# A change to a kernel

A Trainium2 kernel in raw Bass. Each change is traced through the code before it is run; then its result is given, and at the end why.

## The inputs

From the reference program:

~~~python
D_MODEL = 1024
BATCH = 1
SEQ = 512
DEPTH = 2
DEC_BATCH = 1
DEC_SEQ = 32
PAST_LEN = 256
CHUNK = 64
Q_BLOCK = 128
N_HEADS = 8
HEAD_DIM = 64
V_DIM = 2 * HEAD_DIM
ATTN_QK = N_HEADS * HEAD_DIM
ATTN_V = N_HEADS * V_DIM
D_LRU = D_MODEL
LRU_BLOCKS = 16
LRU_BW = D_LRU // LRU_BLOCKS
CONV_W = 4
LRU_C = 8.0
D_FF = 4 * D_MODEL
EPS = 1e-6
NEG = -1e30
IN_SIZES = (ATTN_QK, ATTN_QK, ATTN_QK, ATTN_QK, ATTN_V, D_LRU, D_LRU, D_MODEL, D_MODEL)
D_IN = 4 * ATTN_QK + ATTN_V + 2 * D_LRU + 2 * D_MODEL
kernel_name = "hybrid_diffattn_rglru_streaming_step"
_drawn_inputs = setup_inputs
def setup_inputs(seed: int = 0) -> dict:
    key = jax.random.key(seed)
    ks = jax.random.split(key, 32)
    f32 = jnp.float32
    nrm = lambda k, s, sc: jax.random.normal(k, s, f32) * sc
    gain = lambda k, s: 1.0 + 0.05 * jax.random.normal(k, s, f32)
    u = jax.random.uniform(ks[20], (DEPTH, D_LRU), f32, 0.9, 0.999)
    a_base = u ** (1.0 / LRU_C)
    lru_lambda = jnp.log(a_base) - jnp.log1p(-a_base)
    return {
        'x_prompt': nrm(ks[0], (BATCH, SEQ, D_MODEL), 1.0),
        'x_sample': nrm(ks[1], (DEC_BATCH, DEC_SEQ, D_MODEL), 1.0),
        'cache_k': nrm(ks[2], (DEPTH, DEC_BATCH, PAST_LEN, 2 * N_HEADS, HEAD_DIM), 1.0),
        'cache_v': nrm(ks[3], (DEPTH, DEC_BATCH, PAST_LEN, N_HEADS, V_DIM), 1.0),
        'state_conv': nrm(ks[4], (DEPTH, DEC_BATCH, CONV_W - 1, D_LRU), 1.0),
        'state_lru': nrm(ks[5], (DEPTH, DEC_BATCH, D_LRU), 0.5),
        'w_in': nrm(ks[6], (DEPTH, D_MODEL, D_IN), D_MODEL ** -0.5),
        'lambda_q1': nrm(ks[7], (DEPTH, HEAD_DIM), 0.1),
        'lambda_k1': nrm(ks[8], (DEPTH, HEAD_DIM), 0.1),
        'lambda_q2': nrm(ks[9], (DEPTH, HEAD_DIM), 0.1),
        'lambda_k2': nrm(ks[10], (DEPTH, HEAD_DIM), 0.1),
        'g_sub': gain(ks[11], (DEPTH, V_DIM)),
        'conv_w': nrm(ks[12], (DEPTH, CONV_W, D_LRU), CONV_W ** -0.5),
        'conv_b': nrm(ks[13], (DEPTH, D_LRU), 0.01),
        'w_rg': nrm(ks[14], (DEPTH, LRU_BLOCKS, LRU_BW, LRU_BW), LRU_BW ** -0.5),
        'b_rg': nrm(ks[15], (DEPTH, D_LRU), 0.01),
        'w_ig': nrm(ks[16], (DEPTH, LRU_BLOCKS, LRU_BW, LRU_BW), LRU_BW ** -0.5),
        'b_ig': nrm(ks[17], (DEPTH, D_LRU), 0.01),
        'lru_lambda': lru_lambda,
        'w_branch_attn': nrm(ks[18], (DEPTH, ATTN_V, D_MODEL), ATTN_V ** -0.5),
        'w_branch_lru': nrm(ks[19], (DEPTH, D_LRU, D_MODEL), D_LRU ** -0.5),
        'w_out': nrm(ks[21], (DEPTH, D_MODEL, D_MODEL), D_MODEL ** -0.5),
        'w_up': nrm(ks[22], (DEPTH, D_MODEL, D_FF), D_MODEL ** -0.5),
        'w_down': nrm(ks[23], (DEPTH, D_FF, D_MODEL), D_FF ** -0.5),
        'g_mix_pre': gain(ks[24], (DEPTH, D_MODEL)),
        'g_mix_post': gain(ks[25], (DEPTH, D_MODEL)),
        'g_mlp_pre': gain(ks[26], (DEPTH, D_MODEL)),
        'g_mlp_post': gain(ks[27], (DEPTH, D_MODEL)),
    }
def setup_inputs(seed=0):
    import zlib
    import numpy as np
    out = dict(_drawn_inputs(seed))
    spreads = {}
    factors = {'lambda_q2': 3.328, 'b_rg': 29.665, 'b_ig': 8.0}
    for name, (base, spread) in spreads.items():
        noise = np.random.default_rng([zlib.crc32(name.encode()), seed]).standard_normal(out[name].shape)
        drawn = base * np.exp(spread * noise) if base else spread * noise
        out[name] = __import__('jax').numpy.asarray(drawn.astype(out[name].dtype))
    for name, factor in factors.items():
        out[name] = (out[name] * factor).astype(out[name].dtype)
    return out
~~~

## The kernel

This version passes the check below. Parts that the changes do not touch are left out, as marked.

~~~python
import math
from contextlib import ExitStack
import concourse.bass as bass
from concourse import mybir
P = 128
ALU = mybir.AluOpType
ACT = mybir.ActivationFunctionType
F32 = mybir.dt.float32
F32R = mybir.dt.float32r
EPS = 1e-6
NHEAD = 8
HD = 64
# ... lines 13 to 15 left out
KT = 8
NS = 32
NP_ = 512
NT = NS + NP_
# ... lines 20 to 26 left out
WR = 4
TL = 144
T_GB, T_WA, T_WL, T_WO, T_MLP = 48, 56, 64, 72, 80
# ... lines 30 to 34 left out
def need(eng, sem, value, first=False):
    if first or isinstance(value, int) and value <= 0:
# ... lines 37 to 48 stand in the diff
        base = (nc.sbuf_base + 31) // 32 * 32
        arena = {}
        def at(name, shape, dt, offset):
            size = 4
            for s in shape[1:]:
                size *= s
            assert offset + size <= nc.sbuf_usable_end, (name, offset + size)
            arena[name] = (offset, size)
            return nc.alloc_sbuf_tensor_at(name, shape, dt, offset=offset)
# ... lines 58 to 68 left out
        def sem(name):
            return ctx.enter_context(nc.semaphore(name))
        TILE = NT * 4
        X = sb("X", [P, KT, NT])
        W_RAW_AT = room(WR * KT * P * 4)
        w_raw = at("w_raw", [P, WR, KT, P], F32, W_RAW_AT)
        w_lo = at("w_lo", [P, WR, KT, P], F32R, W_RAW_AT)
        W_HI_AT = room(2 * KT * P * 4)
        S_AT = room(14336)
        w_hi = at("w_hi", [P, 5, KT, P], F32R, W_HI_AT)
# ... lines 79 to 123 left out
        o_hi = at("o_hi", [P, KT, NT], F32R, V_AT)
        Y = at("Y", [P, KT, NT], F32, V_AT)
# ... lines 126 to 130 left out
        sq_o = at("sq_o", [P, NT], F32, S_AT + 9216)
        rr_end = at("rr_end", [P, NT], F32, S_AT + 9216 + TILE)
        R_AT = room(7 * 552 * 4)
        U = at("U", [P, 2, 552], F32, R_AT)
        o_ = R_AT + 2 * 552 * 4
# ... lines 136 to 146 stand in the diff
        lprod = at("lprod", [P, HD], F32, BIG + 7 * 4096)
        lsc = at("lsc", [P, 8, KT * 2], F32, BIG + 7 * 4096 + 256)
        y_out = at("y_out", [P, 5, 2, 512], F32, BIG)
# ... lines 150 to 156 stand in the diff
        lambda_chain, param_chain = sem("lambda_chain"), sem("param_chain")
        x_turned, par_turned, par_step, lam_step, lam_act = map(
            sem, ("x_turned", "par_turned", "par_step", "lam_step", "lam_act"))
        h_hi_ready, h_lo_ready, x_squared, x_summed, x_ssq, x_rs = map(
            sem, ("h_hi_ready", "h_lo_ready", "x_squared", "x_summed", "x_ssq", "x_rs"))
        y_squared, y_summed, y_ssq, y_rs, y_scaled, x_new = map(
            sem, ("y_squared", "y_summed", "y_ssq", "y_rs", "y_scaled", "x_new"))
        half_done, half_evacuated, first_halves_out, xsq_ready = map(
            sem, ("half_done", "half_evacuated", "first_halves_out", "xsq_ready"))
        rs_turned, rs_tok_ready = sem("rs_turned"), sem("rs_tok_ready")
        qk_hi_ready, qk_lo_ready, k_turned, k_staged = map(sem, ("qk_hi_ready", "qk_lo_ready", "k_turned", "k_staged"))
        v_bank_done, v_hi_ready, v_lo_ready = sem("v_bank_done"), sem("v_hi_ready"), sem("v_lo_ready")
        stored = [sem("stored0"), sem("stored1")]
        v_stored = sem("v_stored")
        past_landed, past_turned, pk_hi_ready, pk_lo_ready, pv_hi_ready, pv_lo_ready = map(
            sem, ("past_landed", "past_turned", "pk_hi_ready", "pk_lo_ready", "pv_hi_ready", "pv_lo_ready"))
        bias_ready, scores_done, biased, max_ready, exp_done, norm_step, p_ready = map(
            sem, ("bias_ready", "scores_done", "biased", "max_ready", "exp_done", "norm_step", "p_ready"))
        p_turned, pt_hi_ready, pt_lo_ready, pv_done, o_placed = map(
            sem, ("p_turned", "pt_hi_ready", "pt_lo_ready", "pv_done", "o_placed"))
        o_squared, o_ssq, o_rs, o_normed, o_hi_ready, o_lo_ready = map(
            sem, ("o_squared", "o_ssq", "o_rs", "o_normed", "o_hi_ready", "o_lo_ready"))
        wg_zero, wg_landed, hist_ready, conv_first, conv_step, gates_done, lru_act, lru_step = map(
            sem, ("wg_zero", "wg_landed", "hist_ready", "conv_first", "conv_step", "gates_done", "lru_act", "lru_step"))
        gelu_done, ga_done, gb_done, l_hi_ready, l_lo_ready, b_scaled, m_hi_ready, m_lo_ready = map(
            sem, ("gelu_done", "ga_done", "gb_done", "l_hi_ready", "l_lo_ready", "b_scaled", "m_hi_ready", "m_lo_ready"))
        relu2_done, u_hi_ready, u_lo_ready, f_scaled = map(sem, ("relu2_done", "u_hi_ready", "u_lo_ready", "f_scaled"))
        f_gained, half_trio = sem("f_gained"), sem("half_trio")
        out_turned, last_turned, last_placed, out_stored = map(sem, ("out_turned", "last_turned", "last_placed", "out_stored"))
        out_placed, out_placed_dve = sem("out_placed"), sem("out_placed_dve")
        last_stored = sem("last_stored")
        def own_wait(eng):
            eng.nop(nofuse=True)
        def out_bank(grp, half):
            if grp in (1, 2):
                return PX[:, 2, :] if (grp, half) == (1, 0) else PJ[:, 1, 0, :] if (grp, half) == (1, 1) else PX[:, 3 * half, :]
# ... lines 193 to 210 stand in the diff
            return 0 if S == 0 else KT + 10 * (S - 1)
# ... lines 212 to 231 left out
        def columns(name, l, block):
            return A[name].rearrange("l (k p) (b n) -> l b p k n", p=P, n=P)[l, block]
        def pair_source(l, p, j):
            return columns("w_in", l, 4 * j + p if j < 4 else 16 + 8 * ((j - 4) // 2) + 2 * p + j % 2)
# ... lines 236 to 241 left out
        def _(sp):
            sp.dma_start(x_in[0:NS, 0, :], A["x_sample"][0]).then_inc(x_landed, 16)
# ... lines 244 to 274 stand in the diff
                need(sp, out_placed_dve, g - 2)
                to = out["y_sample"][0] if g == 0 else out["y_prompt"][0, P * (g - 1):P * g, :]
                sp.dma_start(to, y_out[0:NS if g == 0 else P, g, :, :].rearrange("p a b -> p (a b)")).then_inc(out_stored, 16)
            sp.wait_ge(out_stored, 16 * 5)
        @block.gpsimd
        def _(pool):
# ... lines 281 to 338 left out
            for l in range(DEPTH):
                for p in range(4):
# ... lines 341 to 345 left out
                    for i in range(4):
                        pool.wait_ge(qk_hi_ready, 4 * g + i + 1)
                        pool.tensor_tensor(qk_lo[:, i, :], T[:, i % 2, :], qk_hi[:, i, :].bitcast(F32), ALU.subtract).then_inc(qk_lo_ready, 1)
# ... lines 349 to 356 left out
                with pool.Fori(0, KT) as i:
                    pool.wait_ge(m_hi_ready, KT * l + i + 1)
                    own_wait(pool)
                    pool.tensor_tensor(m_lo[:, i, :], GB[:, i, :], m_hi[:, i, :].bitcast(F32), ALU.subtract).then_inc(m_lo_ready, 1)
                for c in range(2):
                    with pool.Fori(0, 4) as r:
                        for j in range(4):
# ... lines 364 to 366 left out
                            pool.tensor_tensor(u_lo[:, i, :], T[:, j % 2, :], u_hi[:, i, :].bitcast(F32), ALU.subtract).then_inc(u_lo_ready, 1)
# ... lines 368 to 378 left out
        def _(pe):
# ... lines 380 to 384 left out
            def tile_in(n):
                pe.wait_ge(w_lo_ready, n.value + 1)
            def gemm(n, src, k0, buf, free, first=True, end=True, ks=range(KT), waits=None):
                if ks[0] == 0:
                    tile_in(n)
                    need(pe, evacuated, free)
# ... lines 391 to 397 stand in the diff
                                           start=first and k == 0 and a + b == 0, stop=end and k == KT - 1 and a == 1)
                if ks[-1] == KT - 1:
                    mm.then_inc(tile_done, 1)
# ... lines 401 to 407 stand in the diff
            def half_sum(bank, src, start=True, stop=True):
                return pe.matmul(PX[:, bank, 0:src.shape[-1]], ones[:], src, start=start, stop=stop)
            def x_sums(l, h, ks):
# ... lines 411 to 413 left out
                if ks[-1] == KT - 1:
                    mm.then_inc(x_ssq, 1)
            def y_half_sum(l, s, h):
                pe.wait_ge(y_summed, sums(l, s) + ((7, 9) if s == 0 else (7, 8))[h])
                half_sum(h, acc_y[:, HC[h]]).then_inc(y_ssq, 1)
            def trio(S, tiles):
                l = S // 2
                n, n1, n2 = tiles
                for h in range(2):
                    for k in range(KT):
# ... lines 424 to 429 left out
                        if h == 1 and k == KT - 1:
                            mm.then_inc(tile_done, 1)
# ... lines 432 to 440 left out
                        if k == KT - 1:
                            mm.then_inc(tile_done if h == 1 else half_trio, 1)
                        if h == 0 and k == 4:
                            tile_in(n2)
                        later = range(2 * k - 8, 2 * k - 6) if h == 0 else (k,)
                        if h == 1 or k >= 4:
                            mm = half_gemm(n2, H, 0, trio_bank(2, h), h, later)
                        if h == 1 and k == KT - 1:
                            mm.then_inc(tile_done, 1)
# ... lines 450 to 584 left out
            def down_four(l, c, r):
                first = isinstance(r, int)
                for j in range(4):
                    n = mlp_tile(l, c, 16 + 4 * r, j)
                    half, fresh = j % 2, first and j < 2
                    gemm(n, (u_hi, u_lo), 8 * half, j // 2, (n.value - 1 if fresh else n.value - 2) if half == 0 else 0,
                         first=half == 0, end=half == 1,
                         waits=(u_lo_ready, 16 * (2 * l + c) + 8 * half + 1) if fresh else None)
            def down_end(l):
# ... lines 594 to 605 left out
                half_gemm(n, U_, 0, trio_bank(1, 1), 1, range(6, 8), end=False).then_inc(tile_done, 1)
                half_gemm(n1, U_, 8, trio_bank(1, 1), 1, range(KT), first=False).then_inc(tile_done, 1)
# ... lines 608 to 613 left out
            for k in range(KT):
                need(pe, x_new, k - 1)
# ... lines 616 to 623 left out
                        mm = pe.transpose(o, x_in[:, grp, P * k:P * k + P], ident[:])
# ... lines 625 to 631 stand in the diff
                    if p == 0:
# ... lines 633 to 665 left out
                    for j in range(12):
                        i = pair_tile(l, p, 6 + j // 2)
                        gemm(i, H, 0, i.slot % 2, i.value - 1, ks=range(4 * (j % 2), 4 * (j % 2) + 4))
# ... lines 669 to 672 left out
                        if j >= 2:
# ... lines 674 to 680 stand in the diff
                        pe.wait_ge(o_placed, 10 * (g + 1))
# ... lines 682 to 690 left out
                for first, src, ready in ((T_WA, (o_hi, o_lo), o_lo_ready), (T_WL, (l_hi, l_lo), l_lo_ready)):
                    with pe.Fori(0, KT // 4) as r:
                        for j in range(4):
                            n = mixer_tile(l, first, r, j)
# ... lines 695 to 708 left out
                half_gemm(n, M, 0, trio_bank(0, 1), 1, range(4, 8)).then_inc(tile_done, 1)
                half_gemm(n1, M, 0, trio_bank(1, 1), 1, range(KT)).then_inc(tile_done, 1)
                trio(2 * l + 1, [mlp_tile(l, 0, 0, j) for j in range(3)])
                fourth(2 * l + 1, mlp_tile(l, 0, 0, 3))
                for c in range(2):
# ... lines 714 to 717 left out
                    if c == 0:
                        pe.wait_ge(x_summed, 7 * l + 7)
                        ones_sum(acc_x).then_inc(x_ssq, 1)
# ... lines 721 to 725 left out
            pe.wait_ge(lru_step, 12 * 8 * DEPTH)
# ... lines 727 to 738 left out
                    mm.then_inc(out_turned, 1)
# ... lines 740 to 748 stand in the diff
                l = S // 2
                act.wait_ge(x_new, CHUNKS[c][-1] + 1 if S == 0 else x_count(S) + 5 * h + c + 1)
                for k in CHUNKS[c]:
                    act.activation(h_hi[:, k, HC[h]], X[:, k, HC[h]], ACT.Copy, scale=gain(l, k, R_MPRE if S % 2 else R_GPRE)).then_inc(h_hi_ready, 1)
# ... lines 753 to 768 left out
            def x_square(l, k):
# ... lines 770 to 772 left out
                else:
                    if k > 2:
                        act.wait_ge(x_summed, 7 * l + k - 2)
                    act.activation(sq[:, k % 2, :], X[:, k, :], ACT.Square).then_inc(x_squared, 1)
            def mix_out(l, i, h=None):
# ... lines 778 to 780 left out
                else:
                    act.wait_ge(tile_done, n.value + 1)
# ... lines 783 to 787 left out
                if h is None:
                    act.activation(halves(to), proj(n), ACT.Square, scale=0.5).then_inc(y_squared, 1)
                    act.activation(halves(Y[:, i, :]), proj(n), ACT.Copy, scale=gain(l, i, R_GPOST)).then_inc(evacuated, 1)
# ... lines 791 to 879 left out
            def gate_a(l, p, u):
                act.wait_ge(evacuated, TL * l + 12 * p + 10 + u + 1)
                act.activation(GA[:, 2 * p + u, :], T[:, u, :], ACT.Tanh, scale=0.5).then_inc(ga_done, 1)
            def conv_start(l, p, u):
                g2 = 2 * (4 * l + p) + u
                f = 2 * p + u
                act.wait_ge(evacuated, TL * l + 12 * p + 6 + u + 1)
# ... lines 887 to 901 left out
            def lru_root(l, p, u):
                g2 = 2 * (4 * l + p) + u
                act.wait_ge(lru_step, 12 * g2 + 2)
                act.activation(tm[:], tm[:], ACT.Sqrt, scale=-1.0).then_inc(lru_act, 1)
            def sub_square(l, p, u):
# ... lines 907 to 909 left out
                need(act, o_ssq, g2, first=p + u == 0)
                act.activation(sq_o[:], O[:, 2 * p + u, :], ACT.Square).then_inc(o_squared, 1)
            def sub_log(l, p, u):
                g2 = 2 * (4 * l + p) + u
                act.wait_ge(o_ssq, g2 + 1)
                need(act, o_normed, g2, first=p + u == 0)
# ... lines 916 to 920 left out
            def up_four(l, c, r):
# ... lines 922 to 929 stand in the diff
                    if not isinstance(r, int):
                        own_wait(act)
                    act.activation(u_hi[:, i, :], T[:, j % 2, :], ACT.Copy).then_inc(u_hi_ready, 1)
# ... lines 933 to 935 left out
            def down_four(l, c, r):
                for m in range(2):
                    for half in range(2):
                        split_hi(mlp_tile(l, c, 16 + 4 * r, 2 * m + half) + 1)
                    if c == 1:
                        f_square(l, 2 * r + m)
            def down_end(l):
                split_hi(mlp_tile(l, 1, 28, 1))
# ... lines 944 to 962 left out
            for k in range(KT):
                act.wait_ge(x_turned, k + 1)
                c = NS + 2 * P
                act.activation(X[:, k, 0:c], PJ[:, k % 2, 0, 0:c], ACT.Copy)
                act.activation(X[:, k, c:NT], PJ[:, k % 2, 1, 0:2 * P], ACT.Copy).then_inc(x_new, 1)
            act.wait_ge(par_step, 1)
            load_table(ACT.Ln)
            for i in range(WR):
                split_hi(pair_tile(0, 0, i))
# ... lines 972 to 974 left out
                    x_chunk_square(h, c)
# ... lines 976 to 988 stand in the diff
                            lru_root(l, p - 1, 0)
# ... lines 990 to 1017 left out
                    for j in range(12):
                        if j % 2 == 0:
                            split_hi(pair_tile(l, p, 7 + j // 2))
# ... lines 1021 to 1029 left out
                        if j == 11:
                            gate_a(l, p, 0)
# ... lines 1032 to 1040 stand in the diff
                        lru_root(l, 3, 0)
# ... lines 1042 to 1048 left out
                    act.activation(GB[:, i, :], T[:, i % 2, :], ACT.Tanh, scale=0.5).then_inc(gb_done, 1)
# ... lines 1050 to 1055 stand in the diff
                    if i == 6:
                        sub_log(l, 3, 1)
                        sub_exp(l, 3, 1)
                    for f in o_turns[i]:
                        act.wait_ge(o_normed, 8 * l + f + 1)
                        act.activation(o_hi[:, f, :], O[:, f, :], ACT.Copy).then_inc(o_hi_ready, 1)
# ... lines 1062 to 1068 stand in the diff
                        own_wait(act)
                        act.activation(l_hi[:, i, :], L[:, i, :], ACT.Copy).then_inc(l_hi_ready, 1)
# ... lines 1071 to 1087 stand in the diff
                split_hi(mlp_tile(l, 0, 0, 1))
                mix_out(l, 7, 0)
                renew(l, 0)
                for c in range(2):
                    up_four(l, c, 0)
# ... lines 1093 to 1103 stand in the diff
                        for r in range(3):
                            down_four(l, c, r)
# ... lines 1106 to 1113 left out
            act.activation(last_t[:], PX[:, 3, 0:P], ACT.Copy).then_inc(last_placed, 1)
            for grp in range(5):
                nr = NS if grp == 0 else P
                for half in range(2 if grp < 3 else 1):
                    act.wait_ge(out_turned, 2 * grp + half + 1)
                    act.activation(y_out[0:nr, grp, half, :], out_bank(grp, half)[0:nr, :], ACT.Copy).then_inc(out_placed, 1)
        @block.vector
# ... lines 1121 to 1127 stand in the diff
                    dve.wait_ge(h_hi_ready, 16 * S + 8 * h + k + 1)
                    dve.scalar_tensor_tensor(out=h_lo[:, k, HC[h]], in0=X[:, k, HC[h]], scalar=gain(l, k, R_MPRE if S % 2 else R_GPRE),
                                             in1=h_hi[:, k, HC[h]].bitcast(F32), op0=ALU.mult, op1=ALU.subtract).then_inc(h_lo_ready, 1)
            def x_sum(l, k):
                if k > 0:
# ... lines 1133 to 1135 left out
                    dve.tensor_tensor(acc_x[:], acc_x[:], sq[:, k % 2, :], ALU.add).then_inc(x_summed, 1)
            def y_sum(l, s, t, c=slice(0, NT)):
# ... lines 1138 to 1140 left out
                dve.tensor_tensor(acc_y[:, c], acc_y[:, c], sq[:, t % 2, c], ALU.add).then_inc(y_summed, 1)
# ... lines 1142 to 1314 left out
            def p_split(l, p, s):
# ... lines 1316 to 1318 left out
                dve.tensor_tensor(pt_lo[:, 0:nk, 0:w], PX[:, 2, 0:P * nk].rearrange("p (k c) -> p k c", c=P)[:, :, 0:w],
                                  pt_hi[:, 0:nk, 0:w].bitcast(F32), ALU.subtract).then_inc(pt_lo_ready, 1)
            def past_lo(l, p):
                dve.wait_ge(pk_hi_ready, 4 * l + p + 1)
                dve.tensor_tensor(pk_lo[:], PX[:, 2, :].rearrange("p (m c) -> p m c", m=2), pk_hi[:].bitcast(F32), ALU.subtract).then_inc(pk_lo_ready, 1)
# ... lines 1324 to 1331 left out
            def lru_a(l, p, u):
# ... lines 1333 to 1335 left out
                dve.tensor_tensor(tm[:], aa[:], aa[:], ALU.mult).then_inc(lru_step, 1)
                dve.wait_ge(lru_act, 5 * g2 + 4)
                dve.wait_ge(lru_step, 12 * g2 + 1)
                dve.scalar_tensor_tensor(out=tm[:], in0=tm[:], scalar=1.0, in1=tr[:], op0=ALU.add, op1=ALU.mult).then_inc(lru_step, 1)
                dve.scalar_tensor_tensor(out=ti[:], in0=ti[:], scalar=1.0, in1=uc[:], op0=ALU.add, op1=ALU.mult).then_inc(lru_step, 1)
            def lru_b(l, p, u):
                g2, f = 2 * (4 * l + p) + u, 2 * p + u
                dve.wait_ge(lru_act, 5 * g2 + 5)
                dve.wait_ge(lru_step, 12 * g2 + 3)
                dve.scalar_tensor_tensor(out=ti[:], in0=ti[:], scalar=0.5, in1=tm[:], op0=ALU.mult, op1=ALU.mult).then_inc(lru_step, 1)
                dve.wait_ge(lru_step, 12 * g2 + 4)
                dve.tensor_tensor_scan(tm[:, 0:NS], aa[:, 0:NS], ti[:, 0:NS], gain(l, f, R_SL), ALU.mult, ALU.add).then_inc(lru_step, 1)
                dve.tensor_tensor_scan(tm[:, PR:PR + NP_], aa[:, PR:PR + NP_], ti[:, PR:PR + NP_], 0.0, ALU.mult, ALU.add).then_inc(lru_step, 1)
                dve.wait_ge(gelu_done, g2 + 1)
                dve.wait_ge(lru_step, 12 * g2 + 6)
                dve.tensor_tensor(L[:, f, 0:NS], L[:, f, 0:NS], tm[:, 0:NS], ALU.mult).then_inc(lru_step, 1)
                dve.tensor_tensor(L[:, f, NS:NT], L[:, f, NS:NT], tm[:, PR:PR + NP_], ALU.mult).then_inc(lru_step, 1)
                dve.tensor_copy(last[:, l, 0:3, f], U[:, u, 547:550]).then_inc(lru_step, 1)
                dve.tensor_copy(last[:, l, 3:6, f], U[:, u, NS:NS + 3]).then_inc(lru_step, 1)
                dve.tensor_copy(last[:, l, 6:7, f], tm[:, PR + NP_ - 1:PR + NP_]).then_inc(lru_step, 1)
                dve.tensor_copy(last[:, l, 7:8, f], tm[:, NS - 1:NS]).then_inc(lru_step, 1)
# ... lines 1357 to 1361 left out
            def up_four(l, c, r):
# ... lines 1363 to 1370 stand in the diff
                        if first:
# ... lines 1372 to 1378 left out
            def f_tile(l, m):
                n = mlp_tile(l, 1, 16 + 2 * m - 2 * (m % 2), 2 * (m % 2))
                dve.wait_ge(tile_done, n.value + 2)
# ... lines 1382 to 1387 left out
                dve.tensor_tensor(Y[:, m, :], Y[:, m, :], r2q[:], ALU.mult).then_inc(f_scaled, 1)
            def down_four(l, c, r):
                for j in range(2):
                    m, n = 2 * r + j, mlp_tile(l, c, 16 + 4 * r, 2 * j)
                    for half in range(2):
                        split_lo(n + (half + 1))
                    if c == 0:
                        dve.wait_ge(tile_done, n.value + 2)
                        for half in range(2):
                            cl = slice(HT * half, HT * half + HT)
                            if not isinstance(r, int) and half == 0:
                                own_wait(dve)
                            dve.tensor_copy(Y[:, m, cl], PJ[:, j, half, 0:HT]).then_inc(evacuated, 1)
                    else:
                        f_tile(l, m)
                        if m > 1:
                            y_sum(l, 1, m - 1)
# ... lines 1405 to 1474 left out
            for l in range(DEPTH):
                link(dve.tensor_tensor(neg_lam[:, l:l + 1], lsc[:, 7, 2 * l + 1:2 * l + 2], lsc[:, 7, 2 * l:2 * l + 1], ALU.subtract))
                link(dve.tensor_scalar(neg_lam[:, l:l + 1], neg_lam[:, l:l + 1], -lam_init[l], None, ALU.add))
            split_lo(pair_tile(0, 0, 0))
            split_lo(pair_tile(0, 0, 1))
            for c in range(5):
                h_rest(0, 0, c)
            split_lo(pair_tile(0, 0, 2))
            for c in range(5):
                h_rest(0, 1, c)
# ... lines 1485 to 1491 stand in the diff
                            split_lo(pair_tile(l, p, i + 1 if i < 4 else 6))
                        if i == 3 and p > 0:
                            split_lo(pair_tile(l, p, 5))
                        if i == 2 and p > 0:
                            lru_a(l, p - 1, 0)
# ... lines 1497 to 1506 stand in the diff
                            dve.tensor_copy(rs_tok[:], PX[:, 0, 0:10].rearrange("p (g c) -> p g c", c=2)[:, :, 0]).then_inc(rs_tok_ready, 1)
# ... lines 1508 to 1525 left out
                    for j in range(12):
# ... lines 1527 to 1544 left out
                        if j >= 10:
# ... lines 1546 to 1554 stand in the diff
                        dve.wait_ge(ga_done, 2 * (4 * l + 3) + i + 1)
                    else:
                        dve.wait_ge(gb_done, 8 * l + i - 1)
                    times_rs(T[:, i % 2, :], n)
                    if i == 3:
                        conv(l, 3, 1)
                        lru_b(l, 3, 0)
                        sub_norm(l, 3, 0)
# ... lines 1563 to 1567 left out
                    for f in o_turns[i]:
                        dve.wait_ge(o_hi_ready, 8 * l + f + 1)
                        dve.tensor_tensor(o_lo[:, f, :], O[:, f, :], o_hi[:, f, :].bitcast(F32), ALU.subtract).then_inc(o_lo_ready, 1)
# ... lines 1571 to 1577 stand in the diff
                        dve.wait_ge(ga_done, 8 * (l + 1))
                        dve.scalar_tensor_tensor(out=halves(GA[:, i, :]), in0=halves(GA[:, i, :]), scalar=1.0, in1=proj(n),
                                                 op0=ALU.add, op1=ALU.mult).then_inc(evacuated, 1)
# ... lines 1581 to 1587 stand in the diff
                                                 op0=ALU.add, op1=ALU.mult).then_inc(evacuated, 1)
                        dve.wait_ge(evacuated, n.value + 1)
# ... lines 1590 to 1600 stand in the diff
                y_sum(l, 0, 6, HC[0])
                split_lo(mlp_tile(l, 0, 0, 1))
                y_sum(l, 0, 7, HC[0])
                renew(l, 0)
                for c in range(2):
                    up_four(l, c, 0)
                    with dve.Fori(1, 4) as r:
                        up_four(l, c, r)
                    down_four(l, c, 0)
                    if c == 0:
                        with dve.Fori(1, 4) as r:
                            down_four(l, c, r)
                    else:
                        down_four(l, c, 1)
# ... lines 1615 to 1652 left out
~~~

## The check

Each version is built for the chip and then run in the instruction-level simulator with its race detector on. The run must end, and the outputs must be finite and agree with the reference within bounds. A version can fail by a data race, a semaphore race, a deadlock, NaN or inf, wrong values, a read of memory that it has not written, or a refusal by the build. The simulator fills memory that was never written with NaN and refuses most reads of bytes that still belong to an earlier tile. The race detector takes semaphore waits and drains, with what follows from them, as order. Queue order serves between TensorE's matmuls and transposes, except in the row-tile case below; on another engine it does not order a compute instruction's write after an earlier compute instruction's read, whatever the distance. It also counts as data races, when nothing orders them, two engines on one PSUM bank and 32-partition quadrant, reads included; two matmuls from different row tiles of one tiling mode into one bank and quadrant; and two Pool instructions in which different Q7 cores both read or both write the same 16 partitions, the cores being counted from each operand's start partition. A wait on an engine's compute instruction covers its earlier compute instructions. Most reads of SBUF or PSUM bytes last written under another tensor's name are refused, padding included.

## Change 1, to the kernel above

~~~diff
--- before.py
+++ after.py
@@ -37,12 +37,16 @@
         return
     eng.wait_ge(sem, value)
 class TileNo:
-    def __init__(self, value, slot, hi=None, held=None, deep=False):
-        self.value, self.slot, self.deep = value, slot, deep
+    def __init__(self, value, slot, hi=None, held=None, deep=False, apart=0):
+        self.value, self.slot, self.deep, self.apart = value, slot, deep, apart
         self.hi = (slot if deep else slot % 2) if hi is None else hi
         self.held = (0 if deep else value - 1) if held is None else held
     def __add__(self, k):
-        return TileNo(self.value + k, (self.slot + k) % WR, deep=self.deep)
+        return TileNo(self.value + k, (self.slot + k) % WR if self.slot < WR else k % WR, deep=self.deep, apart=self.apart)
+    def landed(self):
+        if self.slot == WR:
+            return 16 * (self.apart + 1)
+        return 4 * (self.value - self.slot) + (16 - 16 * self.apart if self.slot == 0 else 16)
 def hybrid_encoder(nc, A, out):
     DEPTH = A["w_in"].shape[0]
     with ExitStack() as ctx:
@@ -136,11 +140,13 @@
         uc, tr, aa, ti, tm = (at(n, [P, LW], F32, o_ + i * 552 * 4) for i, n in enumerate(["uc", "tr", "aa", "ti", "tm"]))
         pk_raw = at("pk_raw", [P, 2, 2, P], F32, o_ + 3 * 552 * 4)
         pv_raw = at("pv_raw", [P, 2, 2 * VD], F32, o_ + 4 * 552 * 4)
+        first_raw = at("first_raw", [P, KT, P], F32, R_AT)
+        first_lo = at("first_lo", [P, KT, P], F32R, R_AT)
         acc_x = at("acc_x", [P, NT], F32, R_AT)
-        acc_y = at("acc_y", [P, NT], F32, R_AT + TILE)
-        sq = at("sq", [P, 2, NT], F32, R_AT + 2 * TILE)
-        rn = at("rn", [P, NT], F32, R_AT + 4 * TILE)
-        r2q = at("r2q", [P, NT], F32, R_AT + 5 * TILE)
+        acc_y = at("acc_y", [P, NT], F32, R_AT + 4576)
+        sq = at("sq", [P, 2, NT], F32, R_AT + 4576 + TILE)
+        rn = at("rn", [P, NT], F32, R_AT + 4576 + 3 * TILE)
+        r2q = at("r2q", [P, NT], F32, R_AT + 4576 + 4 * TILE)
         x_in = at("x_in", [P, 5, KT * P], F32, BIG)
         rows = at("rows", [32, KT * P], F32, BIG + 5 * 4096)
         lq = at("lq", [P, 2, 4, HD], F32, BIG + 6 * 4096)
@@ -150,7 +156,7 @@
         last_t = at("last_t", [P, P], F32, BIG + 5 * 4096)
         PJ = ctx.enter_context(nc.psum_tensor("PJ", [P, 2, 2, 512], F32))
         PX = ctx.enter_context(nc.psum_tensor("PX", [P, 4, 512], F32))
-        w_landed = [sem(f"w_landed{i}") for i in range(WR)]
+        w_landed = [sem(f"w_landed{i}") for i in range(WR + 1)]
         w_hi_ready, w_lo_ready, tile_done, evacuated = map(sem, ("w_hi_ready", "w_lo_ready", "tile_done", "evacuated"))
         x_landed, par_landed, lam_landed = map(sem, ("x_landed", "par_landed", "lam_landed"))
         const_step, ident_ready = sem("const_step"), sem("ident_ready")
@@ -193,18 +199,31 @@
             if grp == 3:
                 return PX[:, 1, :] if half == 0 else PJ[:, 1, 1, :]
             return PJ[:, 0, half, :]
+        def raw(n):
+            return first_raw[:] if n.slot == WR else w_raw[:, n.slot, :, :]
+        def low(n):
+            return first_lo if n.slot == WR else w_lo[:, n.slot, :, :]
         def mixer_tile(l, first, r, j):
-            return TileNo(TL * l + first + 4 * r + j, j)
+            return TileNo(TL * l + first + 4 * r + j, j, deep=True, apart=2 * l + 1)
         def pair_tile(l, p, i):
             n = TL * l + 12 * p + i
-            if p == 0 and i < 4:
-                return TileNo(n, i, (0, 1, 2, 4)[i], 0)
+            if p == 0 and i == 0:
+                return TileNo(n, WR, WR, 0, apart=2 * l)
+            if p == 0 and i < 5:
+                return TileNo(n, i % WR, i % WR, 0, apart=2 * l + 1)
             hi = 2 if i == 5 else (i + p + (i > 5)) % 2
-            return TileNo(n, i % WR, hi, n - (2 if i in (5, 6, 7) else 1))
+            return TileNo(n, i % WR, hi, n - (2 if i in (5, 6, 7) else 1), apart=2 * l + 1)
+        def gate_b_tile(l, i):
+            if i < 2:
+                return TileNo(TL * l + T_GB + i, i, apart=2 * l + 1)
+            return TileNo(TL * l + T_GB + i, i % WR, deep=True, apart=2 * l + 1)
         def out_tile(l, i):
-            return TileNo(TL * l + T_WO + i, i % WR, deep=i > 5)
+            return TileNo(TL * l + T_WO + i, i % WR, deep=True, apart=2 * l + 1)
         def mlp_tile(l, c, later, j):
-            return TileNo(TL * l + (T_MLP + 32 * c) + later + j, j, deep=True)
+            n = TL * l + (T_MLP + 32 * c) + later + j
+            if isinstance(n, int) and n == TL * l + T_MLP:
+                return TileNo(n, WR, WR, 0, deep=True, apart=2 * l + 1)
+            return TileNo(n, j, deep=True, apart=2 * l + 2)
         def trio_bank(j, h):
             return PJ[:, j, h, 0:HW[h]] if j < 2 else PX[:, 2 + h, 0:HW[h]]
         def x_count(S):
@@ -244,31 +263,46 @@
             sp.dma_start(x_in[:, 1:5, :], A["x_prompt"][0].rearrange("(g t) d -> t g d", t=P)).then_inc(x_landed, 16)
             def load(n, source):
                 sp.wait_ge(tile_done, n.value - WR + 1)
-                sp.dma_start(w_raw[:, n.slot, :, :], source).then_inc(w_landed[n.slot], 16)
+                sp.dma_start(raw(n), source).then_inc(w_landed[n.slot], 16)
+            def load_early(n, source):
+                need(sp, tile_done, n.value - 2 * WR + 1)
+                sp.dma_start(raw(n), source).then_inc(w_landed[n.slot], 16)
+            def load_apart(n, source):
+                sp.dma_start(raw(n), source).then_inc(w_landed[n.slot], 16)
             def load_layer(l):
                 def pair(p, first=0):
                     for j in range(first, 12):
                         load(TileNo(TL * l + 12 * p + j, j % WR), pair_source(l, p, j))
-                pair(0, WR)
+                pair(0, WR + 1)
                 with sp.Fori(1, 4) as p:
                     pair(p)
                 for first, name, block in ((T_GB, "w_in", 48), (T_WA, "w_branch_attn", 0), (T_WL, "w_branch_lru", 0), (T_WO, "w_out", 0)):
                     with sp.Fori(0, KT // WR) as r:
                         for j in range(WR):
                             load(TileNo(TL * l + first + WR * r + j, j), columns(name, l, block + WR * r + j))
+                sp.wait_ge(lru_step, 12 * 8 * (l + 1))
+                load_apart(mlp_tile(l, 0, 0, 0), columns("w_up", l, 0))
+                load_early(mlp_tile(l, 0, 4, 0), columns("w_up", l, 4))
+                for j in range(1, WR):
+                    load(mlp_tile(l, 0, 0, j), columns("w_up", l, j))
+                for j in range(1, WR):
+                    load(mlp_tile(l, 0, 4, j), columns("w_up", l, 4 + j))
                 for c in range(2):
-                    with sp.Fori(0, 4) as r:
+                    with sp.Fori(0 if c else 2, 4) as r:
                         for j in range(WR):
                             load(mlp_tile(l, c, 4 * r, j), columns("w_up", l, 16 * c + 4 * r + j))
                     with sp.Fori(0, 4) as r:
                         for j in range(WR):
                             load(mlp_tile(l, c, 16 + 4 * r, j), down_source(l, c, j % 2, 2 * r + j // 2))
-            for i in range(WR):
-                sp.dma_start(w_raw[:, i, :, :], pair_source(0, 0, i)).then_inc(w_landed[i], 16)
+            for i in range(WR + 1):
+                load_apart(pair_tile(0, 0, i), pair_source(0, 0, i))
             for l in range(DEPTH):
                 load_layer(l)
                 if l < DEPTH - 1:
-                    for i in range(WR):
+                    sp.wait_ge(x_ssq, 3 * l + 3)
+                    load_apart(pair_tile(l + 1, 0, 0), pair_source(l + 1, 0, 0))
+                    load_early(pair_tile(l + 1, 0, WR), pair_source(l + 1, 0, WR))
+                    for i in range(1, WR):
                         load(pair_tile(l + 1, 0, i), pair_source(l + 1, 0, i))
             for g in range(5):
                 sp.wait_ge(out_placed, 2 * g + 2 if g < 3 else g + 4)
@@ -391,7 +425,7 @@
                 for k in ks:
                     if waits is not None:
                         pe.wait_ge(waits[0], waits[1] + k)
-                    w = (w_hi[:, n.hi, k, :], w_lo[:, n.slot, k, :])
+                    w = (w_hi[:, n.hi, k, :], low(n)[:, k, :])
                     for a, b in ((0, 0), (0, 1), (1, 0)):
                         for half in range(2):
                             mm = pe.matmul(PJ[:, buf, half, 0:HT], w[a], src[b][:, k0 + k, HT * half:HT * half + HT],
@@ -401,7 +435,7 @@
             H = (h_hi, h_lo)
             def half_gemm(n, src, k0, o, h, ks, first=True, end=True):
                 for k in ks:
-                    w = (w_hi[:, n.hi, k, :], w_lo[:, n.slot, k, :])
+                    w = (w_hi[:, n.hi, k, :], low(n)[:, k, :])
                     for a, b in ((0, 0), (0, 1), (1, 0)):
                         mm = pe.matmul(o, w[a], src[b][:, k0 + k, HC[h]], start=first and k == 0 and a + b == 0, stop=end and k == KT - 1 and a == 1)
                 return mm
@@ -625,7 +659,6 @@
                 mm.then_inc(x_turned, 1)
             pe.wait_ge(x_new, KT)
             for l in range(DEPTH):
-                N = TileNo(TL * l, 0)
                 for p in range(4):
                     g = 4 * l + p
                     n, n1, n2, n3 = (pair_tile(l, p, i) for i in range(4))
@@ -674,7 +707,7 @@
                             turn_p(l, p, j - 2)
                 g = 4 * l + 3
                 for i in range(8):
-                    n = N + (T_GB + i)
+                    n = gate_b_tile(l, i)
                     gemm(n, H, 0, n.slot % 2, n.value - 1)
                     if i == 0:
                         weigh_v(l, 3, 9)
@@ -740,9 +773,9 @@
         @block.scalar
         def _(act):
             def split_hi(n, first=False):
-                act.wait_ge(w_landed[n.slot], 4 * (n.value - n.slot) + 16)
+                act.wait_ge(w_landed[n.slot], n.landed())
                 need(act, tile_done, n.held, first=first)
-                act.activation(w_hi[:, n.hi, :, :], w_raw[:, n.slot, :, :], ACT.Copy).then_inc(w_hi_ready, 1)
+                act.activation(w_hi[:, n.hi, :, :], raw(n), ACT.Copy).then_inc(w_hi_ready, 1)
             def load_table(func):
                 act.activation(warm[:], eps_col[:], func)
             def h_chunk(S, h, c):
@@ -922,8 +955,10 @@
                 first = isinstance(r, int) and c == 0
                 for j in range(4):
                     n, i = mlp_tile(l, c, 4 * r, j), 4 * r + j
-                    if not (first and j < 3):
+                    if not first:
                         split_hi(n + 1)
+                    elif j == 1:
+                        split_hi(mlp_tile(l, 0, 4, 0))
                     act.wait_ge(evacuated, n.value + 1)
                     act.activation(T[:, j % 2, :], T[:, j % 2, :], ACT.Square).then_inc(relu2_done, 1)
                     act.wait_ge(relu2_done, 16 * (2 * l + c) + i + 1)
@@ -976,13 +1011,14 @@
             x_rs_half(0, 0)
             x_rs_half(0, 1)
             for l in range(DEPTH):
-                N = TileNo(TL * l, 0)
                 for p in range(4):
                     for i in range(5):
-                        if p > 0 or i > 2:
+                        if p > 0 or i == 4:
                             split_hi(pair_tile(l, p, i + 1 if i < 4 else 6))
                         if i == 3:
                             split_hi(pair_tile(l, p, 5))
+                        if i == 1 and p == 0:
+                            split_hi(pair_tile(l, p, 4))
                         if i == 2 and p > 0:
                             gate_acts(l, p - 1, 0)
                             conv_start(l, p - 1, 1)
@@ -1032,9 +1068,11 @@
                             gate_a(l, p, 1)
                         if j == 6:
                             conv_start(l, p, 0)
+                split_hi(gate_b_tile(l, 1))
                 for i in range(8):
-                    n = N + (T_GB + i)
-                    split_hi(n + 1)
+                    n = gate_b_tile(l, i)
+                    if i > 0:
+                        split_hi(gate_b_tile(l, i + 2) if i < 6 else mixer_tile(l, T_WA, 0, i - 6))
                     if i == 2:
                         gate_acts(l, 3, 0)
                         conv_start(l, 3, 1)
@@ -1050,6 +1088,7 @@
                     if i == 0:
                         place_o(l, 3, 9)
                         sub_square(l, 3, 0)
+                        split_hi(gate_b_tile(l, 2))
                         load_table(ACT.Exp)
                     if i == 4:
                         sub_square(l, 3, 1)
@@ -1062,7 +1101,7 @@
                 with act.Fori(0, KT // 4) as r:
                     for j in range(4):
                         n, i = mixer_tile(l, T_WA, r, j), 4 * r + j
-                        split_hi(n + 1)
+                        split_hi(n + 2)
                         if j == 0:
                             act.wait_ge(tile_done, TL * l + T_WA)
                         act.wait_ge(lru_step, 12 * (8 * l + i + 1))
@@ -1071,17 +1110,16 @@
                 with act.Fori(0, KT // 4) as r:
                     for j in range(4):
                         n, i = mixer_tile(l, T_WL, r, j), 4 * r + j
-                        split_hi(n + 1)
+                        split_hi(n + 2)
                         act.wait_ge(b_scaled, 8 * l + i + 1)
                         own_wait(act)
                         act.activation(m_hi[:, i, :], GB[:, i, :], ACT.Copy).then_inc(m_hi_ready, 1)
                 load_table(ACT.Ln)
                 for i in range(6):
                     if i < 5:
-                        split_hi(out_tile(l, i + 1))
+                        split_hi(out_tile(l, i + 2))
                     mix_out(l, i)
                     if i == 4:
-                        split_hi(out_tile(l, 6))
                         split_hi(out_tile(l, 7))
                         split_hi(mlp_tile(l, 0, 0, 0))
                 mix_out(l, 6, 0)
@@ -1093,11 +1131,11 @@
                     with act.Fori(1, 4) as r:
                         up_four(l, c, r)
                     if c == 0:
+                        down_four(l, c, 0)
                         act.wait_ge(x_ssq, 3 * l + 3)
                         act.activation(halves(r2q[:]), PX[:, 0:2, 0:HT], ACT.Ln, scale=1.0 / (KT * P), bias=eps_col[:, 0:1]).then_inc(x_rs, 1)
                         act.wait_ge(x_rs, 6 * l + 5)
                         act.activation(r2q[:], r2q[:], ACT.Exp, scale=-1.0).then_inc(x_rs, 1)
-                        down_four(l, c, 0)
                         with act.Fori(1, 4) as r:
                             down_four(l, c, r)
                     else:
@@ -1121,7 +1159,7 @@
         def _(dve):
             def split_lo(n):
                 dve.wait_ge(w_hi_ready, n.value + 1)
-                dve.tensor_tensor(w_lo[:, n.slot, :, :], w_raw[:, n.slot, :, :], w_hi[:, n.hi, :, :].bitcast(F32), ALU.subtract).then_inc(w_lo_ready, 1)
+                dve.tensor_tensor(low(n)[:], raw(n), w_hi[:, n.hi, :, :].bitcast(F32), ALU.subtract).then_inc(w_lo_ready, 1)
             def h_rest(S, h, c):
                 l = S // 2
                 for k in CHUNKS[c]:
@@ -1363,8 +1401,10 @@
                 first = isinstance(r, int) and c == 0
                 for j in range(4):
                     n = mlp_tile(l, c, 4 * r, j)
-                    if not (first and j < 3):
+                    if not first:
                         split_lo(n + 1)
+                    elif j == 2:
+                        split_lo(mlp_tile(l, 0, 4, 0))
                     if not (first and j < 2):
                         dve.wait_ge(u_lo_ready, 16 * (2 * l + c) + 4 * r + j - 1)
                         dve.wait_ge(tile_done, n.value + 1)
@@ -1485,7 +1525,6 @@
             split_lo(pair_tile(0, 0, 3))
             first_two_out(0)
             for l in range(DEPTH):
-                N = TileNo(TL * l, 0)
                 for p in range(4):
                     for i in range(5):
                         if p > 0 or i == 4:
@@ -1497,10 +1536,11 @@
                         if i == 3 and p > 0:
                             conv(l, p - 1, 1)
                             lru_b(l, p - 1, 0)
+                        if i == 2 and p == 0:
+                            split_lo(pair_tile(l, p, 4))
                         if p > 0 and i < 4 or i in (2, 3):
                             qk_tile(l, p, i)
                         if i == 2 and p == 0:
-                            split_lo(pair_tile(l, p, 4))
                             split_lo(pair_tile(l, p, 5))
                         if i == 3 and p == 0:
                             dve.wait_ge(rs_turned, l + 1)
@@ -1546,9 +1586,10 @@
                             gated_tile(l, p, j - 8)
                         if j == 10:
                             conv(l, p, 0)
+                split_lo(gate_b_tile(l, 1))
                 for i in range(8):
-                    n = N + (T_GB + i)
-                    split_lo(n + 1)
+                    n = gate_b_tile(l, i)
+                    split_lo(gate_b_tile(l, i + 2) if i < 6 else mixer_tile(l, T_WA, 0, i - 6))
                     if i == 2:
                         lru_a(l, 3, 0)
                     if i < 2:
@@ -1571,7 +1612,7 @@
                 with dve.Fori(0, KT // 4) as r:
                     for j in range(4):
                         n, i = mixer_tile(l, T_WA, r, j), 4 * r + j
-                        split_lo(n + 1)
+                        split_lo(n + 2)
                         dve.wait_ge(l_hi_ready, 8 * l + i + 1)
                         dve.tensor_tensor(l_lo[:, i, :], L[:, i, :], l_hi[:, i, :].bitcast(F32), ALU.subtract).then_inc(l_lo_ready, 1)
                         dve.wait_ge(tile_done, n.value + 1)
@@ -1581,7 +1622,7 @@
                 with dve.Fori(0, KT // 4) as r:
                     for j in range(4):
                         n, i = mixer_tile(l, T_WL, r, j), 4 * r + j
-                        split_lo(n + 1)
+                        split_lo(n + 2)
                         dve.wait_ge(tile_done, n.value + 1)
                         dve.wait_ge(gb_done, 8 * (l + 1))
                         dve.scalar_tensor_tensor(out=halves(GB[:, i, :]), in0=halves(GB[:, i, :]), scalar=1.0, in1=proj(n),
@@ -1590,11 +1631,10 @@
                         dve.tensor_tensor(GB[:, i, :], GB[:, i, :], GA[:, i, :], ALU.add).then_inc(b_scaled, 1)
                 for i in range(6):
                     if i < 5:
-                        split_lo(out_tile(l, i + 1))
+                        split_lo(out_tile(l, i + 2))
                     if i > 1:
                         y_sum(l, 0, i - 1)
                     if i == 4:
-                        split_lo(out_tile(l, 6))
                         split_lo(out_tile(l, 7))
                         split_lo(mlp_tile(l, 0, 0, 0))
                 y_sum(l, 0, 5)
~~~

### Trace

1. The hunks, in order:
- `TileNo` gains `apart` and `landed()`; `__add__` handles slot 4.
- `first_raw`/`first_lo` (4096 bytes) go to R_AT. `acc_y`, `sq`, `rn` and `r2q` move to R_AT+4576 onward; `acc_x` stays.
- There are five `w_landed` semaphores.
- `raw` and `low` are new. Mixer, out and most gate-B tiles become deep; pair tile 0 and MLP tile 0 take slot 4.
- SP gets `load_early`, `load_apart` and new waits on `lru_step` and `x_ssq`.
- PE, ACT and DVE use `low`/`raw`; splits move one tile earlier. ACT's `down_four(l, c, 0)` moves ahead of the `r2q` logarithm.

2. Do the landing counts match? Slot 0 skips tiles 144l and 144l+80.
- Tile 4: 4·4+16−16 = 16, the first load of slot 0.
- Tile 48: 192+16−16 = 192, twelve loads (4..48).
- Tile 84: 336+16−32 = 320, twenty loads (4..84 without 80).
- Tile 148: 592+16−48 = 560, thirty-five loads (4..148 without 80 and 144).
- Slot 4: tiles 0, 80 and 144 wait for 16, 32 and 48, its first three loads.
Slots 1 to 3 keep the old formula and all their loads. In `mlp_tile`, a register `r` fails `isinstance(n, int)`, and only c=0, later 0, j=0 equals TL·l+80. The counts agree.

3. Can a load overwrite a slot in use? Tile 84 in raw slot 0 follows tile 76; `load_early` waits for n−7 = 77, so tile 76 has completed. Tile 148 follows 140 and waits for 141. Loads through `load` wait for n−3. In layer 0, tiles 1 to 4 fill four fresh slots, and `pair(0, WR + 1)` starts at tile 5, which waits for tile_done 2, so tile 1 is done.

4. Is `w_hi` safe with `held=0`? From gate tile 52 on, a deep tile n other than the apart tile uses hi n%4, whose previous user is n−4 (or n−8 around the apart tile); the landing wait follows the load's `tile_done` wait.
- Gate tile 48 (hi 0, held 47) follows 46 in hi 0. Tile 49 (hi 1, held 48) follows 47. Tile 50 in hi 2 follows 41, and its load waits for 47.
- Pair tiles 0 to 4 have hi 4,1,2,3,0. Tile 5 (hi 2) waits for 3, so tile 2 is done. Tile 6 (hi 1) waits for 4, tile 7 (hi 0) for 5.
Each reuse has a completion behind it.

5. `w_hi` starts in an 8192-byte room and is 20480 bytes long, so hi 2 is S_AT+0..4096, hi 3 4096..8192 and hi 4 8192..12288. Do these meet live S buffers? `sq_o` (9216..11392) and `rr_end` (11392..13568) touch only hi 4. Tile 80 is split at out i=4, after `o_normed` was waited for by the `o_hi` copies. Gate tile 50 is split after `place_o(l, 3, 9)`, which takes the last product of group 3. Hi 3 now also holds pair tile 3, where hi 4 served before. The attention buffers in S are left out, so what lies at 4096..8192 when tile 3 is live is not visible.

6. Are the splits complete and in order, as `w_hi_ready` and `w_lo_ready` demand? Pair tile 12 of p=3 is gate tile 48, with hi (12+3+1)%2 = 0, agreeing with `gate_b_tile`. Then 49; i=0 to 5 give 50 to 55; i=6,7 give 56,57; mixer `n + 2` gives 58 to 73; out gives 74 to 78, then 79 and 80. Tile 81 follows, and 84 is split at j=1 (ACT) and j=2 (DVE); r=1 resumes at 85. The splits of 82 and 83 are in unseen lines, as they already were. In p=0, tile 4 goes at i=1 and 2, then 5, then 6. No tile is doubled or skipped in print.

7. Could the earlier splits deadlock? DVE at gate i=0 waits for ACT's split of 50, behind `place_o(l, 3, 9)`. That needs PE's `weigh_v(l, 3, 9)`, after gemm 48, whose low half is split before. It also needs DVE's last `p_split`; the printed i=0 code has none, and PE turns that block at j=11. The DVE lines around j=11 are left out, but nothing printed puts that work behind the new wait. Tile 53 on DVE at i=3 needs tile_done 50, so gemm 49, which needs tile 47 evacuated and 48's evacuation at i=0. That moves forward.

8. SP at the MLP: 84 needs 77, 81 needs 78, 83 needs 80, 85 needs 82, in an order PE can satisfy. `lru_step` 96(l+1) was already required by ACT's mixer copies. At the layer's end, `x_ssq` 3l+3 comes from the ones sum after up c=0, before the remaining tiles need nothing further from SP. The moved ACT `down_four` needs tiles to 100, thus tile_done 97; tile 96 uses PJ and follows the ones sum, without reading `r2q`. No cycle closes.

9. R bytes: `acc_y` is 4576..6752, `sq` to 11104, `rn` to 13280, `r2q` to 15456, exactly 7·552·4. `first_raw` (0..4096) overlaps `acc_x` (0..2176) and U. SP's `lru_step` wait covers U's readers before tile 80 lands. Tile 144 lands after `x_ssq` 3l+3, so PE has read `acc_x`. Is `acc_x` written while PE reads tile 80? The printed ACT `up_four` waits for evacuated 81 at j=0, which implies tile 80 complete. The calls of `x_square` are in omitted lines; their place after that wait is not shown.

10. Past loads: `pk_raw` is 11040..13088 and `pv_raw` 13248..15296. Formerly `pk_raw` met only `r2q` (10880..13056) and `pv_raw` met none of these; now `pk_raw` meets the tail of `sq` and `rn`, and `pv_raw` meets `rn` and `r2q`. The next layer's past DMA therefore needs order after the final `rn` read. The issuing lines and their waits are omitted and unchanged. Likewise U's history write must follow PE's read of `first_lo`, and that write is unseen. These are open places rather than faults shown.

11. Operands: DVE and ACT take SBUF tensors of the old shapes, `first_lo` is F32R like `w_lo`, and the DMA writes `first_raw` before that name is read. `low(n)[:]` is a plain slice. Legal.

12. No printed line yields a fault: counts, hi slots, split order and load order all close. The riskiest accesses are the R-region overlays: `first_raw` is closed by `sp.wait_ge(lru_step, 12 * 8 * (l + 1))` and `sp.wait_ge(x_ssq, 3 * l + 3)`, while `pk_raw`/`pv_raw` against the moved `rn`/`r2q` rests on unseen waits. A pass is forecast; if it fails, a data race in R or S is the likeliest form.

Verdict before the run: it passes the check (chance of passing: 64 in 100).

### Result

The version deadlocked.

~~~text
DeadlockException: Deadlock detected!
simulate(): machine quiescent with 8 timeline(s) still parked — deadlock:
  Core 0: DVE waits for ACT, ACT waits for DVE.
  The program has branches, so an instruction said to be still to come may never run.
  Core 0: DVE is stuck at I-20190 (TensorTensor, kernel.py:1162): w_hi_ready (Sem105) is 50 and must be >= 51. ACT I-16646 (Activation, kernel.py:778) would add 1, but comes 4 instructions after I-16638, where ACT is stuck; 173 more instructions would add to it.
  Core 0: ACT is stuck at I-16638 (Activation, kernel.py:1087): evacuated (Sem108) is 48 and must be >= 49. DVE I-20193 (TensorTensor, kernel.py:1259) would add 1, but comes 2 instructions after I-20190, where DVE is stuck; 173 more instructions would add to it.
  Core 0: SP is stuck at I-22990 (FusedRegOps, just before kernel.py:266): tile_done (Sem107) is 49 and must be >= 50. PE I-5771 (Matmult, kernel.py:431) would add 1, but comes 48 instructions after I-5723, where PE is stuck; 162 more instructions would add to it.
  Core 0: PE is stuck at I-5723 (EventSemaphore, just before kernel.py:431): o_placed (Sem166) is 39 and must be >= 40. ACT I-16640 (Activation, kernel.py:908) would add 1, but comes 1 instruction after I-16638, where ACT is stuck; 40 more instructions would add to it.
  Core 0: PL is stuck at I-1501 (EventSemaphore, just before kernel.py:394): m_hi_ready (Sem187) is 0 and must be >= 1. ACT I-16846 (Activation, kernel.py:1116) would 
~~~

## Trying a fix

DVE lacks w_hi_ready 51, the high half of gate tile 50. ACT lacks evacuated 49, which the `GB` tanh at gate i=0 needs. DVE gives that count in `times_rs` of tile 48, but the change puts `split_lo(gate_b_tile(l, i + 2) ...)` ahead of it. ACT makes tile 50's high half only after that tanh, `place_o(l, 3, 9)` and `sub_square`. PE's o_placed 40 and SP's tile_done 50 follow; PL's line is cut. A repair can let DVE evacuate tile 48 before asking for 50. Moving ACT's split ahead of `place_o` would likely overwrite live attention data in S, so DVE's split moves to the start of i=1, its old place. From i=1 on, ACT splits before its tanh; the mixer and out splits also precede their evacuation waits.

~~~diff
--- before.py
+++ after.py
@@ -1590,5 +1590,8 @@
                 for i in range(8):
                     n = gate_b_tile(l, i)
-                    split_lo(gate_b_tile(l, i + 2) if i < 6 else mixer_tile(l, T_WA, 0, i - 6))
+                    if i == 1:
+                        split_lo(gate_b_tile(l, 2))
+                    if i > 0:
+                        split_lo(gate_b_tile(l, i + 2) if i < 6 else mixer_tile(l, T_WA, 0, i - 6))
                     if i == 2:
                         lru_a(l, 3, 0)
~~~

DVE now evacuates tile 48 first, so ACT can pass its tanh, place the last product and split tile 50. DVE then splits 50 and 51 at i=1, keeping every low half once and in order; gemm 50 only needs its half later. The patch adds no buffer or count. The remaining risk lies in later code this deadlock hid: `first_lo` against U, and `pk_raw` and `pv_raw` against the moved `rn` and `r2q`, whose waits are left out. Chance of passing: 73 in 100.

The patched version passed the check.

The run bears out the order: the deadlock is gone and the change's later stages and moved overlays ran clean in the simulator; the patched version was not run on a chip. The patch cures the cycle. It gives up DVE's lead for tile 50 alone, so that split is back where the kernel before the change had it. The objection to moving ACT's split ahead of `place_o` is a guess at left-out lines; no run tested it.

## Why change 1 failed

The rule comes from the code and the message: two in-order streams wait on each other, each with the increment that the other needs behind its own wait. The Trainium skill's PSUM page calls the ScalarE and VectorE queues strict FIFO, so a chip would hang too (not run).

Before the change, DVE's first split in this loop was that of tile 49, and ACT issued its `split_hi(n + 1)` at the top of the trip, before the Tanh.

The trace in hindsight. Step 7 went wrong. It named the right DVE wait and then followed only "behind `place_o(l, 3, 9)`" through PE and `p_split`. It never put ACT's own Tanh on `T[:, i % 2, :]` into the chain, though that line is printed just ahead of the `if i == 0:` block holding the new `split_hi`. The wait on `evacuated` ahead of the Tanh is among the left-out lines; the message shows it. The closing words "48's evacuation at i=0. That moves forward" assumed that evacuation could be reached; it sits behind the very wait under test.

Step 6 checked that the split numbers ascend on each engine, which they do, but not what each engine does between them. Step 12 therefore closed "split order" too early and ranked the R and S overlays first. The open places of steps 5 and 10 are not faults that the check found: the patched version keeps those layouts and passed. The landing counts, slots and byte ranges recount correctly.

To carry over. When the producer's or the consumer's step of a handoff is moved to another place in a loop, write the trip that now holds it for producer and consumer side by side, and check that nothing ahead of the producer's step needs work that the consumer does only after waiting for it.
